# A change to a kernel

A Trainium2 kernel in raw Bass. Each change is traced through the code before it is run; then its result is given, and at the end why.

## The inputs

From the reference program:

~~~python
D_MODEL = 1024
BATCH = 1
SEQ = 256
DEPTH = 1
CHUNK = 64
Q_BLOCK = 128
DSA_HEADS = 8
DSA_HEAD_DIM = D_MODEL // DSA_HEADS
IDX_HEADS = 8
IDX_DIM = 64
IDX_TOPK_MAX = 256
GLA_HEADS = 4
GLA_DK = D_MODEL // 2 // GLA_HEADS
GLA_DV = D_MODEL // GLA_HEADS
GATE_RANK = 16
GATE_TAU = 16.0
N_EXPERTS = 32
TOP_K = 4
D_FF = D_MODEL
SWIGLU_LIMIT = 7.0
SWIGLU_ALPHA = 1.702
EXPERT_BLOCK = 128
EPS = 1e-6
IN_SIZES = (DSA_HEADS * DSA_HEAD_DIM, DSA_HEADS * DSA_HEAD_DIM, DSA_HEADS * DSA_HEAD_DIM,
            IDX_HEADS * IDX_DIM, IDX_DIM, IDX_HEADS,
            GLA_HEADS * GLA_DK, GLA_HEADS * GLA_DK, GLA_HEADS * GLA_DV, GLA_HEADS * GLA_DV,
            GATE_RANK, D_MODEL, D_MODEL)
IN_WIDTH = sum(IN_SIZES)
kernel_name = 'hybrid_dsa_gla_moe_adaln_block'
_drawn_inputs = setup_inputs
def setup_inputs(seed: int = 0) -> dict:
    key = jax.random.key(seed)
    ks = jax.random.split(key, 24)
    D = D_MODEL
    def nrm(k, shape, scale):
        return jax.random.normal(k, shape, jnp.float32) * scale
    return {
        'x': nrm(ks[0], (BATCH, SEQ, D), 1.0),
        'c': nrm(ks[1], (BATCH, D), 1.0),
        'w_ada': nrm(ks[2], (DEPTH, D, 6 * D), D ** -0.5),
        'b_ada': nrm(ks[3], (DEPTH, 6 * D), 0.02),
        'norm1_g': 1.0 + nrm(ks[4], (DEPTH, D), 0.02),
        'w_in': nrm(ks[5], (DEPTH, D, IN_WIDTH), D ** -0.5),
        'w_gate_lr': nrm(ks[6], (DEPTH, GATE_RANK, GLA_HEADS * GLA_DK), GATE_RANK ** -0.5),
        'b_gate': nrm(ks[7], (DEPTH, GLA_HEADS * GLA_DK), 0.1),
        'gla_norm_g': 1.0 + nrm(ks[8], (DEPTH, GLA_DV), 0.02),
        'w_branch_a': nrm(ks[9], (DEPTH, DSA_HEADS * DSA_HEAD_DIM, D), (DSA_HEADS * DSA_HEAD_DIM) ** -0.5),
        'w_branch_b': nrm(ks[10], (DEPTH, GLA_HEADS * GLA_DV, D), (GLA_HEADS * GLA_DV) ** -0.5),
        'w_out': nrm(ks[11], (DEPTH, D, D), D ** -0.5),
        'norm2_g': 1.0 + nrm(ks[12], (DEPTH, D), 0.02),
        'router_w': nrm(ks[13], (DEPTH, D, N_EXPERTS), D ** -0.5),
        'router_b': nrm(ks[14], (DEPTH, N_EXPERTS), 0.01),
        'w_gate_up': nrm(ks[15], (DEPTH, N_EXPERTS, D, 2 * D_FF), D ** -0.5),
        'b_gate_up': nrm(ks[16], (DEPTH, N_EXPERTS, 2 * D_FF), 0.02),
        'w_down': nrm(ks[17], (DEPTH, N_EXPERTS, D_FF, D), D_FF ** -0.5),
        'b_down': nrm(ks[18], (DEPTH, N_EXPERTS, D), 0.02),
        'final_g': 1.0 + nrm(ks[19], (D,), 0.02),
    }
def setup_inputs(seed=0):
    import zlib
    import numpy as np
    out = dict(_drawn_inputs(seed))
    spreads = {}
    factors = {'gla_norm_g': 3.889,
     'b_gate_up': 6.732,
     'b_down': 8.0,
     'final_g': 7.897,
     'router_b': 3.764}
    for name, (base, spread) in spreads.items():
        noise = np.random.default_rng([zlib.crc32(name.encode()), seed]).standard_normal(out[name].shape)
        drawn = base * np.exp(spread * noise) if base else spread * noise
        out[name] = __import__('jax').numpy.asarray(drawn.astype(out[name].dtype))
    for name, factor in factors.items():
        out[name] = (out[name] * factor).astype(out[name].dtype)
    return out
~~~

## The kernel

This version passes the check below. Parts that the changes do not touch are left out, as marked.

~~~python
import itertools
import math
from contextlib import ExitStack
import concourse.bass as bass
from concourse import mybir
F32 = mybir.dt.float32
I32 = mybir.dt.int32
BF16 = mybir.dt.bfloat16
ALU = mybir.AluOpType
ACT = mybir.ActivationFunctionType
AX = mybir.AxisListType
ds = bass.ds
P = 128
# ... lines 14 to 24 left out
SLOTS = 64
# ... lines 26 to 59 left out
def hybrid_block(nc, x, c, w_ada, b_ada, norm1_g, w_in, w_gate_lr, b_gate, gla_norm_g, w_branch_a, w_branch_b, w_out,
                 norm2_g, router_w, router_b, w_gate_up, b_gate_up, w_down, b_down, final_g, out):
    _, T, D = x.shape
    TT, KT = T // P, D // P
# ... lines 64 to 69 left out
    E = w_gate_up.shape[1]
    MAXB = E + T * TOP_K // SLOTS
# ... lines 72 to 74 left out
    col, at = {}, 0
# ... lines 76 to 84 left out
    with ExitStack() as ctx:
        KB = 1024
        base = 16512
        def sb(name, at_kb, shape, dt=F32):
            return nc.alloc_sbuf_tensor_at(name, shape, dt, offset=base + int(at_kb * KB))
        def sem(name):
            return ctx.enter_context(nc.semaphore(name))
# ... lines 92 to 145 left out
        ident = sb("ident", 194, [P, P])
# ... lines 147 to 149 left out
        before = sb("before", 195.5, [P, P])
# ... lines 151 to 155 left out
        def small(name, shape, dt=F32):
            n = 1
            for s in shape[1:]:
                n *= s
            t = sb(name, m_at[0], shape, dt)
            m_at[0] += (n * 4 + 31) // 32 * 32 / KB
            assert base + m_at[0] * KB <= 229368
            return t
        params = small("params", [P, 4 * KT + GH])
        ccol, bcol = params[:, 0:KT], params[:, KT:3 * KT]
        g1, bg = params[:, 3 * KT:4 * KT], params[:, 4 * KT:4 * KT + GH]
        csig = small("csig", [P, KT])
        gain1 = small("gain1", [P, KT])
        shift1 = small("shift1", [P, KT])
        wis = small("wis", [P, TT, IH])
        gsum = small("gsum", [P, GH, NCH])
        decay = small("decay", [P, GH, NCH])
        top8 = [small(f"top8_{i}", [P, 8]) for i in range(2)]
        mx = small("mx", [P, 24])
        nmx = small("nmx", [P, 24])
        esum = small("esum", [P, 24])
        erec = small("erec", [P, 24])
        sq = small("sq", [P, 8])
        sqe = small("sqe", [P, 8])
        root = small("root", [P, 8])
        rs = small("rs", [P, 8])
        rt_a = small("rt_a", [P, 8])
        rt_b = small("rt_b", [P, 8])
# ... lines 184 to 189 left out
        wts = sb("wts", 186, [P, TT, E])
        wts4 = sb("wts4", 187.5, [P, TT, 2, E])
        slot_id = sb("slot_id", 186.25, [P, TT, E])
        blocks = sb("blocks", 186.5, [P, E])
        blk_t = sb("blk_t", 186.75, [P, E])
        first_slot = small("first_slot", [P, TT])
        slot0 = small("slot0", [P, TT])
        steps8 = small("steps8", [P, T // SLOTS])
        over = sb("over", 188.25, [P, E, T // SLOTS])
        rpart = sb("rpart", 152, [P, T])
        table = small("table", [1, 2 * (MAXB + 1) + 2 * E + 1], I32)
        ends = [0, MAXB + 1, 2 * (MAXB + 1), 2 * (MAXB + 1) + E, 2 * (MAXB + 1) + 2 * E, 2 * (MAXB + 1) + 2 * E + 1]
        table_e, table_w, table_x, table_used, table_n = (table[0:1, a:b] for a, b in zip(ends, ends[1:]))
        sorts_row = small("sorts_row", [P, E])
        sorts_col = small("sorts_col", [3 * E, 1])
        place_of = small("place_of", [3 * E, E])
# ... lines 206 to 208 left out
        over_col = sb("over_col", 187.25, [3 * E, T // SLOTS])
# ... lines 210 to 214 left out
        blocks_col, key_col, rank_col, place_col, place16, first_col, first1, end_col = (
            sb(n, 149.375 + i / 32, [3 * E, 1]) for i, n in enumerate(
                ("blocks_col", "key_col", "rank_col", "place_col", "place16", "first_col", "first1", "end_col")))
        expert_no = small("expert_no", [3 * E, 1])
        of_block = small("of_block", [3 * E, MAXB + 1])
        primer = small("primer", [P, 14])
        iota = small("iota", [P, SLOTS])
        warm = small("warm", [P, 2])
        param_rows = sb("param_rows", 144, [4 * KT + GH, P])
        gt2q = sb("gt2q", 149.75, [P, 512])
        pick = sb("pick", 151.75, [P, TT, SLOTS], BF16)
        part = [sb(f"part{i}", at, [P, TT, D], BF16) for i, at in enumerate((120, 124, 190))]
# ... lines 227 to 229 left out
        xg = sb("xg", 128, [P, 4, P])
        gx = sb("gx", 130, [P, 512])
        gcl = sb("gcl", 132, [P, 512])
        sig = sb("sig", 134, [P, 512])
        act_t = sb("act_t", 138, [P, 512])
# ... lines 235 to 241 stand in the diff
        final = sb("final", 0, [P, TT, D])
        junk2 = sb("junk2", 132, [P, D])
        landing = [sb(f"landing{i}", at, [P, 2, 2048]) for i, at in enumerate((168, 104, 152))]
        fgl = sb("fgl", 168, [P, D])
        bank = [ctx.enter_context(nc.psum_tensor(f"bank{i}", [P, 512], F32)) for i in range(8)]
        sum_bank = [[bank[6], bank[7]], [bank[0], bank[1]]]
        gu_bank = [bank[4], bank[3]]
        x_bank, a_bank = bank[2], bank[5]
        tile_full = sem("tile_full")
        out_act = sem("out_act")
        out_dve = sem("out_dve")
        piece_in = [sem(f"piece_in{i}") for i in range(NP2)]
        x_in, wsm_in, wgl_in, late_in = (sem(n) for n in ("x_in", "wsm_in", "wgl_in", "late_in"))
        param_in, param_full, param_out = (sem(n) for n in ("param_in", "param_full", "param_out"))
        g2_in, fg_in, brow_in = sem("g2_in"), sem("fg_in"), sem("brow_in")
        modq_ready = sem("modq_ready")
        pool_step, dve_step, act_step = sem("pool_step"), sem("dve_step"), sem("act_step")
        consts_ready = sem("consts_ready")
        gain1_ready = sem("gain1_ready")
        csig_ready, silc_ready, xss_ready, xvar_ready, xroot_ready, xn_ready = (
            sem(n) for n in ("csig_ready", "silc_ready", "xss_ready", "xvar_ready", "xroot_ready", "xn_ready"))
        softp_ready, gsum_ready, gexp_ready, gdiff_ready, gdec_ready, kd_ready = (
            sem(n) for n in ("softp_ready", "gsum_ready", "gexp_ready", "gdiff_ready", "gdec_ready", "kd_ready"))
        rel_used, at_masked, s_ready = sem("rel_used"), sem("at_masked"), sem("s_ready")
        nmx_ready, exp_ready, prob_ready, gsig_ready = sem("nmx_ready"), sem("exp_ready"), sem("prob_ready"), sem("gsig_ready")
        oss_ready, ovar_ready, oroot_ready, yb_ready = (sem(n) for n in ("oss_ready", "ovar_ready", "oroot_ready", "yb_ready"))
        merged_ready, x2_ready, x2ss_ready, x2var_ready, x2root_ready, h2_ready = (
            sem(n) for n in ("merged_ready", "x2_ready", "x2ss_ready", "x2var_ready", "x2root_ready", "h2_ready"))
        ranks_ready, places_ready, wt_full, wt_out = (sem(n) for n in ("ranks_ready", "places_ready", "wt_full", "wt_out"))
        rneg_ready, rexp_ready, chosen_ready, wts_ready, tables_ready = (
            sem(n) for n in ("rneg_ready", "rexp_ready", "chosen_ready", "wts_ready", "tables_ready"))
        unit_landed = [sem(f"unit_landed{n}") for n in range(6)]
        x2_kept, x2_back = sem("x2_kept"), sem("x2_back")
        gu_in = [sem(f"gu_in{j}") for j in range(8)]
        dn_in = [sem(f"dn_in{j}") for j in range(4)]
        bgu_in, bd_in = sem("bgu_in"), sem("bd_in")
        gu_used = [sem(f"gu_used{j}") for j in range(8)]
        dn_used = [sem(f"dn_used{j}") for j in range(3)]
        bias3_ready = sem("bias3_ready")
        part_ready, left_ready, gate_ready, esel_ready, scaled_act, scaled_dve = (sem(n) for n in ("part_ready", "left_ready", "gate_ready", "esel_ready", "scaled_act", "scaled_dve"))
        sel_ready, gath_full, gx_out, gxT_full, xg_out = (
            sem(n) for n in ("sel_ready", "gath_full", "gx_out", "gxT_full", "xg_out"))
        selw_ready, selwT_full, selw_out = sem("selw_ready"), sem("selwT_full"), sem("selw_out")
        gu_full, gcl_ready, ucl_ready, sig_ready, gs_ready, act_ready = (
            sem(n) for n in ("gu_full", "gcl_ready", "ucl_ready", "sig_ready", "gs_ready", "act_ready"))
# ... lines 287 to 292 stand in the diff
        def tile(name):
            return bank[NUMBER[name] % 8]
        def wait_tile(eng, name):
            eng.wait_ge(tile_full, NUMBER[name] + 1)
        def wait_read(eng, name):
            if name.startswith("sum"):
# ... lines 299 to 303 left out
        class Steps:
            def __init__(self, eng, own):
                self.eng, self.own, self.count, self.last = eng, own, {}, None
            def __call__(self, ins, signal=None):
                signal = signal or self.own
                ins.then_inc(signal, 1)
                self.count[signal.name] = self.count.get(signal.name, 0) + 1
                self.last = (signal, self.count[signal.name])
            def settle(self):
                self.eng.wait_ge(*self.last)
        block = ctx.enter_context(nc.Block())
        @block.sync
        def _(sp):
# ... lines 317 to 324 left out
            def land(e, n):
                w, rows, r = ((w_gate_up, slice(n * 2 * P, (n + 1) * 2 * P), 2) if n < 4 else
                              (w_down, slice((n - 4) * 4 * P, (n - 3) * 4 * P), 4))
                src = w[0, e, rows, :] if isinstance(e, int) else w[0, ds(e, 1), rows, :].rearrange("a p n -> (a p) n")
                sp.dma_start(landing[n % 3][:].rearrange("p a n -> p (a n)"),
                             src.rearrange("(p r) n -> p (r n)", r=r)).then_inc(unit_landed[n], 16)
            for n, (kind, i, last) in enumerate(PIECES):
# ... lines 332 to 339 left out
                if n == 7:
                    sp.dma_start(gng[:], gla_norm_g[0:1, :].to_broadcast([P, DV])).then_inc(late_in, 16)
# ... lines 342 to 346 left out
            for j in range(8):
                user = [last for n, (_, _, last) in enumerate(PIECES) if n % NP2 == j // 2][-1]
# ... lines 349 to 356 left out
            def expert_at(place):
                return sp.value_load(table_x[0:1, place:place + 1] if isinstance(place, int) else table_x[0:1, ds(place, 1)], min_val=0, max_val=E - 1)
# ... lines 359 to 372 left out
            with sp.Fori(1, E - 1) as place:
                land_rest(place)
                expert = expert_at(sp.snap(place + 1))
# ... lines 376 to 380 left out
            sp.dma_start(fgl[:], final_g.rearrange("(a n) -> a n", a=1).to_broadcast([P, D])).then_inc(fg_in, 16)
# ... lines 382 to 390 left out
        def _(pool):
            step = Steps(pool, pool_step)
            step(nc.gpsimd.memset(ident[:], 0.0))
# ... lines 394 to 396 left out
            step(nc.gpsimd.iota(iota[:], [[1, SLOTS]], base=0, channel_multiplier=0, allow_small_or_imprecise_dtypes=True))
            step.settle()
            step(nc.gpsimd.affine_select(out=ident[:], in_=ident[:], compare_op=ALU.not_equal, fill=1.0, base=0,
                                         pattern=[[-1, P]], channel_multiplier=1))
            for q in range(4):
                v = stack[32 * q:32 * q + 32, :]
                step.settle()
                step(nc.gpsimd.affine_select(out=v, in_=v, compare_op=ALU.not_equal, fill=1.0, base=0,
                                             pattern=[[-1, 32]], channel_multiplier=1))
# ... lines 406 to 411 stand in the diff
            wait_out(pool, "AT")
            for half in range(2):
                v = AT[64 * half:64 * half + 64, :].rearrange("p (c i) -> p c i", i=CHUNK)
                step(nc.gpsimd.affine_select(out=v, in_=v, compare_op=ALU.is_ge, fill=0.0, base=0,
                                             pattern=[[0, 2 * GH], [1, CHUNK]], channel_multiplier=-1), at_masked)
            wait_tile(pool, "ya3")
            pool.dma_start(sc2g[:], norm2_g[0:1, :].to_broadcast([P, D])).then_inc(g2_in, 16)
            for part, dst in ((2, gt1), (3, sh2), (5, gt2), (4, fgb)):
                pool.dma_start(dst[:], b_ada[0:1, part * D:(part + 1) * D].to_broadcast([P, D])).then_inc(brow_in, 16)
# ... lines 421 to 426 left out
            step(nc.gpsimd.iota(steps8[:], [[SLOTS, T // SLOTS]], base=0, channel_multiplier=0,
# ... lines 428 to 430 left out
            for i in range(3):
                step(nc.gpsimd.iota(expert_no[E * i:E * (i + 1), :], [[0, 1]], base=0, channel_multiplier=1,
                                    allow_small_or_imprecise_dtypes=True))
                step.settle()
            step(nc.gpsimd.memset(sorts_row[:], float(SLOTS)))
            step(nc.gpsimd.memset(sorts_col[:], float(SLOTS)))
# ... lines 437 to 441 left out
            at = 0
            for first, n in ((3, 5), (7, 4), (5, 4), (1, 5), (2, 5), (4, 4), (6, 4), (0, 1)):
                step.settle()
                step(nc.gpsimd.iota(place_of[:, at:at + n], [[7, n]], base=first, channel_multiplier=0,
                                    allow_small_or_imprecise_dtypes=True), numbers_ready if first == 0 else None)
                at += n
            wait_out(pool, "ab7")
            pool.wait_ge(bias3_ready, 1)
            for q in range(2):
                step.settle()
                step(nc.gpsimd.tensor_copy(gt2q[64 * q:64 * q + 64, :], gt2[64 * q:64 * q + 64, 512 * q:512 * q + 512]), gate_ready)
# ... lines 453 to 456 left out
            with pool.Fori(1, E) as e:
                free = pool.value_load(table_used[0:1, ds(e, 1)], min_val=1, max_val=MAXB + 1)
# ... lines 459 to 465 left out
        def _(act):
# ... lines 467 to 473 left out
            def take(name, *ops):
                wait_tile(act, name)
                for n, (o, i, f, kw) in enumerate(ops):
# ... lines 477 to 482 left out
            step(A(params[:], bank[7][:, 0:4 * KT + GH], ACT.Copy), param_out)
# ... lines 484 to 486 left out
            for t in range(TT):
                step(A(xn[:, t, :], xs[:, t, :], ACT.Square, accum_out=sq[:, t:t + 1]), xss_ready)
            act.wait_ge(xvar_ready, 1)
            step(A(root[:, 0:TT], sqe[:, 0:TT], ACT.Sqrt), xroot_ready)
            for i in range(4):
                take(f"ada{i}", (modp[i][:], tile(f"ada{i}")[:], ACT.Copy, {}))
# ... lines 493 to 495 left out
            take("small", (kiT[0:64, :], tile("small")[0:64, 0:T], ACT.Copy, {}),
                 (kiT[64:P, :], tile("small")[0:64, 0:T], ACT.Copy, {}),
                 (wiT[:], tile("small")[64:64 + IH, 0:T], ACT.Copy, dict(scale=float(IH) ** -0.5)),
                 (lrT[:], tile("small")[96:96 + RANK, 0:T], ACT.Copy, {}))
            for i in range(2):
                take(f"qi{i}", (qiT[:, 2 * i:2 * i + 2, :].rearrange("p a b -> p (a b)"), tile(f"qi{i}")[:], ACT.Copy,
                                dict(scale=IDX_DIM ** -0.5)))
            take("wi", (wis[:].rearrange("p t h -> p (t h)"), tile("wi")[:, 0:TT * IH], ACT.Copy, {}))
# ... lines 504 to 512 left out
            def take_qk(dst, kind, i):
                take(f"{kind}{i}", (dst[:, 2 * i:2 * i + 2, :].rearrange("p a b -> p (a b)"), tile(f"{kind}{i}")[:], ACT.Copy, {}))
            def take_rows(dst, kind, i):
                cc, t = divmod(i, TT)
                take(f"{kind}{i}", (dst[:, t, 512 * cc:512 * cc + 512], tile(f"{kind}{i}")[:], ACT.Copy, {}))
            take_qk(qaT, "qa", 0)
            take_qk(qaT, "qa", 1)
            for n, name in enumerate(["sx0", "sx1", "sy0", "sy1", "sy2", "sy3"]):
# ... lines 521 to 534 left out
            for t in range(TT):
                take(f"kdT{t}", (kdt[:, t, :], tile(f"kdT{t}")[:], ACT.Copy, {}))
            take("AT", (AT[:], tile("AT")[:], ACT.Copy, {}))
# ... lines 538 to 543 left out
            def exps(g):
                n, w = (4, P) if g < 2 else (2, 2 * P)
                act.wait_ge(nmx_ready, g + 1)
                for j in range(n):
                    ins = A(prob[g % 4][:, j * w:(j + 1) * w], prob[g % 4][:, j * w:(j + 1) * w], ACT.Exp,
                            bias=nmx[:, 4 * g + j:4 * g + j + 1], accum_out=esum[:, 4 * g + j:4 * g + j + 1])
# ... lines 550 to 554 left out
            def take_probT(g):
                if g >= 4:
                    wait_tile(act, f"ya{g - 4}")
                take(f"pt{g}", (probT[g % 4][:], tile(f"pt{g}")[:], ACT.Copy, {}))
            def take_ya(i):
                t, half = divmod(i, 2)
                take(f"ya{i}", (yaT[:, 4 * half:4 * half + 4, t * P:(t + 1) * P],
                                tile(f"ya{i}")[:].rearrange("p (h q) -> p h q", h=4), ACT.Copy, {}))
# ... lines 563 to 578 left out
            for i in range(4):
                wait_tile(act, f"o{i}")
                for j in range(2):
                    step(A(ojunk[:], tile(f"o{i}")[:, j * DV:(j + 1) * DV], ACT.Square,
                           accum_out=sq[:, 2 * i + j:2 * i + j + 1]), oss_ready)
# ... lines 584 to 590 left out
            def take_T(dst, kind, i):
                t, half = divmod(i, 2)
                take(f"{kind}{i}", (dst[:, 4 * half:4 * half + 4, t * P:(t + 1) * P],
                                    tile(f"{kind}{i}")[:].rearrange("p (h q) -> p h q", h=4), ACT.Copy, {}))
# ... lines 595 to 604 left out
            step(A(warm[:, 0:1], ident[:, 0:1], ACT.Sqrt))
            def square_sum(t, cc):
                act.wait_ge(x2_ready, 2 * t + cc + 1)
                step.settle()
                step(A(junk[:, 0:512], xs[:, t, 512 * cc:512 * cc + 512], ACT.Square, accum_out=sq[:, 2 * cc + t:2 * cc + t + 1]),
# ... lines 610 to 613 left out
            def take_partial(t):
                take(f"rp{t}", (rpart[:, t * P:(t + 1) * P], tile(f"rp{t}")[:, 0:P], ACT.Copy, {}))
# ... lines 616 to 627 left out
            step(A(warm[:, 1:2], ident[:, 0:1], ACT.Exp))
# ... lines 629 to 632 left out
            step(A(gx[:], x_bank[:], ACT.Copy), gx_out)
            act.wait_ge(gxT_full, 1)
            step(A(xg[:].rearrange("p j s -> p (j s)"), x_bank[:], ACT.Copy), xg_out)
            act.wait_ge(gate_ready, 3)
            for i in range(3):
                for t in range(TT):
                    if i > 0:
                        act.wait_ge(left_ready, TT * (i - 1) + t + 1)
                    step(A(part[i][:, t, :], (left if i else h2)[:, t, :], ACT.Copy), part_ready)
            act.wait_ge(wt_full, 1)
            A(wT[:], x_bank[:, 0:P], ACT.Copy).then_inc(wt_out, 1)
            act.wait_ge(tables_ready, 1)
            nb = act.value_load(table_n, min_val=E, max_val=MAXB)
            def act_block(g1_, g2_):
                act.wait_ge(gu_full, g1_)
                A(sig[:], gu_bank[0][:], ACT.Sigmoid, scale=ALPHA).then_inc(sig_ready, 1)
                if g2_ is not None:
                    act.wait_ge(gath_full, g2_)
                    A(gx[:], x_bank[:], ACT.Copy).then_inc(gx_out, 1)
                act.wait_ge(actT_full, g1_)
                A(actT[:].rearrange("p c s -> p (c s)"), a_bank[:], ACT.Copy).then_inc(actT_out, 1)
                if g2_ is not None:
# ... lines 655 to 662 stand in the diff
            step(A(warm[:, 0:1], ident[:, 0:1], ACT.Sqrt))
            for t in range(TT):
                for q in range(2):
                    act.wait_ge(add_done, 2 * t + q + 1)
                    step.settle()
                    step(A(junk2[:, 0:512], xs[:, t, 512 * q:512 * q + 512], ACT.Square, accum_out=sq[:, 2 * q + t:2 * q + t + 1]),
# ... lines 669 to 672 left out
            for q in range(2):
                cols_ = slice(512 * q, 512 * q + 512)
                step(A(final[:, 0, cols_], weighed[:, cols_], ACT.Copy, scale=rs[:, 0:1]), scaled_act)
        @block.vector
        def _(dve):
            V = nc.vector
            step = Steps(dve, dve_step)
            def chain(ins, signal=None):
                step(ins, signal)
                step.settle()
# ... lines 683 to 694 left out
            step(V.tensor_copy(silc[:], csig[:].unsqueeze(2).to_broadcast([P, KT, 32])), silc_ready)
# ... lines 696 to 718 left out
            chain(V.scalar_tensor_tensor(z[:], z[:], 0.0, softp[:], ALU.min, ALU.subtract))
            chain(V.tensor_tensor_scan(G[:], reset[:], z[:], 0.0, ALU.mult, ALU.add))
            Gc = G[:].rearrange("p (c i) -> p c i", i=CHUNK)
            chain(V.tensor_copy(gsum[:].rearrange("p h n -> p (h n)").unsqueeze(2), Gc[:, :, CHUNK - 1:CHUNK]), gsum_ready)
            step(V.tensor_tensor(softp[:].rearrange("p (c i) -> p c i", i=CHUNK),
                                 gsum[:].rearrange("p h n -> p (h n)").unsqueeze(2).to_broadcast([P, GH * NCH, CHUNK]), Gc,
                                 ALU.subtract), gdiff_ready)
# ... lines 726 to 728 left out
            for n, (name, t, heads) in enumerate(plan):
# ... lines 730 to 733 left out
                for j, h in enumerate(heads):
# ... lines 735 to 764 left out
            def state(*numbers):
                for half, n in itertools.product(range(2), numbers):
# ... lines 767 to 770 left out
                    for j in range(2):
# ... lines 772 to 774 left out
                        signal = out_dve if j == 1 else None
                        if n == 1:
                            step(V.tensor_copy(dst, src), signal)
                        else:
                            step(V.scalar_tensor_tensor(dst, S[n - 1][:, h * DV:(h + 1) * DV], decay[:, h, n - 1:n], src,
                                                        ALU.mult, ALU.add), signal)
# ... lines 781 to 803 left out
            def gate(i):
# ... lines 805 to 809 left out
                step(V.tensor_tensor(dst, dst, gng[:].unsqueeze(1).to_broadcast([P, 2, DV]), ALU.mult))
# ... lines 811 to 892 left out
            chain(V.tensor_tensor(bgu[:], bgu[:], bias3[:], ALU.subtract))
# ... lines 894 to 897 left out
            chain(V.tensor_tensor(bgu[2 * E:3 * E, :], bgu[2 * E:3 * E, :], bias3[2 * E:3 * E, :], ALU.subtract))
# ... lines 899 to 915 left out
            take_wo(0)
            take_wo(2)
            take_sum(7)
            second_norm(0)
            take_wo(1)
            take_wo(3)
# ... lines 922 to 929 stand in the diff
            step(V.memset(lg[:, :, E:E + TOP_K], PAD))
            for t in range(TT):
                wait_tile(dve, f"rl{t}")
                chain(V.tensor_copy(lg[:, t, 0:E], tile(f"rl{t}")[:, 0:E]), out_dve)
                chain(V.max(r8[:, t, :], lg[:, t, 0:E]))
                step(V.tensor_scalar(nr8[:, t:t + 1], r8[:, t, 0:1], -1.0, None, ALU.mult), rneg_ready)
                chain(V.memset(r8[:, t, TOP_K:8], PAD))
                chain(V.match_replace(lgw[:, t, :], r8[:, t, :], lg[:, t, :], GONE))
                step(V.tensor_scalar(chosen[:, t, :, :], lgw[:, t:t + 1, 0:E].to_broadcast([P, 3, E]), GONE, None, ALU.is_equal),
# ... lines 939 to 944 left out
            for t in range(TT):
                ins = V.tensor_scalar(sel[:, t, :], iota[:], 1.0, first_slot[:, t:t + 1], ALU.add, ALU.is_equal)
            ins.then_inc(sel_ready, 1)
            counts, counts_col = tile("rt")[:, TT * E:TT * E + E], tile("rt")[0:3 * E, (TT + 1) * E:(TT + 1) * E + 1]
            chain(V.tensor_tensor(over_col[:], counts_col.to_broadcast([3 * E, T // SLOTS]), steps8[0:3 * E, :], ALU.is_gt))
            step(V.tensor_tensor(over[:], counts.unsqueeze(2).to_broadcast([P, E, T // SLOTS]),
                                 steps8[:].unsqueeze(1).to_broadcast([P, E, T // SLOTS]), ALU.is_gt))
            chain(V.tensor_reduce(blocks_col[:], over_col[:], AX.X, ALU.add))
            chain(V.tensor_reduce(blocks[:], over[:], AX.X, ALU.add))
            step(V.scalar_tensor_tensor(key_col[:], blocks_col[:], sorts_col[:], expert_no[:], ALU.mult, ALU.subtract))
            chain(V.tensor_tensor(key_row[:], blocks[:], sorts_row[:], ALU.mult))
            chain(V.tensor_tensor(key_row[:], key_row[:], iota[:, 0:E], ALU.subtract))
            step(V.tensor_scalar(blocks_w[:], ones[0:E, 0:3 * E], blocks_col[0:E, :], None, ALU.mult))
            chain(V.scalar_tensor_tensor(dump[:], key_row[0:3 * E, :], key_col[:], ones[0:3 * E, 0:E], ALU.is_gt, ALU.mult,
                                         accum_out=rank_col[:]))
            step(V.tensor_scalar(by_rank[:], iota[0:E, 0:E], rank_col[0:E, :], None, ALU.is_equal), ranks_ready)
            chain(V.scalar_tensor_tensor(dump[:], iota[0:3 * E, 0:E], rank_col[:], place_of[:], ALU.is_equal, ALU.mult,
                                         accum_out=place_col[:]))
            step(V.tensor_scalar(by_place[:], iota[0:E, 0:E], place_col[0:E, :], None, ALU.is_equal))
# ... lines 964 to 966 left out
            chain(V.scalar_tensor_tensor(dump[:], place_of[:], place_col[:], tile("br")[0:3 * E, 0:E], ALU.is_lt, ALU.mult,
                                         accum_out=first_col[:]), out_dve)
            step(V.tensor_scalar(started[:], iota[0:3 * E, 0:MAXB + 1], first_col[:], None, ALU.is_ge))
# ... lines 970 to 973 left out
            step(V.scalar_tensor_tensor(of_block[:], iota[0:3 * E, 0:MAXB + 1], end_col[:], started[:], ALU.is_lt, ALU.mult),
                 places_ready)
            for t in range(TT):
                dve.wait_ge(rexp_ready, t + 1)
                step.settle()
                chain(V.scalar_tensor_tensor(wts[:, t, :], eexp[:, t, :], 1.0, chosen[:, t, 0, :], ALU.mult, ALU.mult,
                                             accum_out=rt_a[:, t:t + 1]))
                chain(V.reciprocal(rt_b[:, t:t + 1], rt_a[:, t:t + 1]))
                chain(V.tensor_scalar(wts[:, t, :], wts[:, t, :], rt_b[:, t:t + 1], None, ALU.mult))
                step(V.tensor_copy(wts4[:, t, :, :], wts[:, t, :].unsqueeze(1).to_broadcast([P, 2, E])), wts_ready)
            chain(V.tensor_scalar(slot0[:], first_slot[:], -1.0, None, ALU.add))
            def select(e):
                for t in range(TT):
                    ins = V.tensor_scalar(pick[:, t, :], iota[:], slot_id[:, t, ds(e, 1)], None, ALU.is_equal)
# ... lines 988 to 1002 stand in the diff
                    dve.wait_ge(part_ready, TT * i + t + 1)
                    if i:
                        dve.wait_ge(left_ready, TT)
                    step(V.tensor_tensor(left[:, t, :], (left if i else h2)[:, t, :], part[i][:, t, :], ALU.subtract), left_ready)
            dve.wait_ge(gath_full, 1)
            subtract_part(0)
            for t in range(TT):
                chain(V.scalar_tensor_tensor(slot_id[:, t, :], tile("te")[:, 256:256 + E], float(SLOTS), ranks[:, t, :],
                                             ALU.mult, ALU.add), out_dve if t == 1 else None)
                chain(V.scalar_tensor_tensor(slot_id[:, t, :], slot_id[:, t, :], 1.0, chosen[:, t, 0, :], ALU.add, ALU.mult))
                chain(V.tensor_scalar(slot_id[:, t, :], slot_id[:, t, :], -1.0, None, ALU.add))
            subtract_part(1)
            dve.wait_ge(gate_ready, 3)
            nb = dve.value_load(table_n, min_val=E, max_val=MAXB)
            def activation(g1_):
                dve.wait_ge(gu_full, g1_)
                V.tensor_scalar(gu_bank[1][:], gu_bank[1][:], LIMIT + 1.0, 1.0 - LIMIT, ALU.min, ALU.max).then_inc(ucl_ready, 1)
                dve.wait_ge(sig_ready, g1_)
                V.scalar_tensor_tensor(gcl[:], gu_bank[0][:], LIMIT, sig[:], ALU.min, ALU.mult).then_inc(gs_ready, 1)
# ... lines 1022 to 1030 stand in the diff
                dve.wait_ge(gath_full, g1_)
                dve.wait_ge(selw_ready, g1_)
                V.tensor_scalar(iota[:], iota[:], float(SLOTS), None, ALU.add).then_inc(iota_ready, 1)
                dve.wait_ge(iota_ready, g1_)
                select(e)
                activation(g1_)
# ... lines 1037 to 1045 stand in the diff
                dve.wait_ge(last_full, t + 1)
                for q in range(2):
                    cols_ = slice(512 * q, 512 * q + 512)
                    step(V.tensor_tensor(xs[:, t, cols_], sum_bank[t][q][:], xs[:, t, cols_], ALU.add), add_done)
            dve.wait_ge(fg_in, 16)
            dve.wait_ge(add_done, 2 * TT)
# ... lines 1052 to 1060 left out
        def _(pe):
            M = nc.tensor.matmul
            filled = [0]
            def keep_busy(into, n):
                for _ in range(n):
                    M(into[:], bias3[:, 0:P], bias3[:, 0:512], start=True, stop=True)
# ... lines 1067 to 1078 left out
            def modulation_part(name, a):
                w = arrived("ada", a)
                ps = begin(name)
                for r in range(2):
                    for q in range(4):
                        k = 4 * r + q
                        ins = M(ps[32 * q:32 * q + 32, :], silc[:, k, :], w[:, k, :], start=(r == 0), stop=(r == 1),
                                tile_position=(0, 32 * q))
                full(ins)
            def by_feature(kind, c, src):
                w = arrived(kind, c)
                for j in range(2):
                    ps = begin(f"{kind}{2 * c + j}")
                    for f in range(2):
                        for k in range(KT):
                            a = (2 * j + f) * P
                            ins = M(ps[:, f * T:(f + 1) * T], w[:, k, a:a + P], src[:, k, :], start=(k == 0), stop=(k == KT - 1))
                    full(ins)
            def by_token(kind, c, src):
                w = arrived(kind, c)
                for t in range(TT):
                    ps = begin(f"{kind}{2 * c + t}")
                    for k in range(KT):
                        ins = M(ps[:], src[:, k, t * P:(t + 1) * P], w[:, k, :], start=(k == 0), stop=(k == KT - 1))
                    full(ins)
            def transposes(name, src, t, half):
                ps = begin(name)
                for j in range(4):
                    a = (4 * half + j) * P
                    ins = nc.tensor.transpose(ps[:, j * P:(j + 1) * P], src[:, t, a:a + P], ident[:])
# ... lines 1109 to 1111 left out
            nc.tensor.transpose(bank[7][:, 0:4 * KT + GH], param_rows[:], ident[0:4 * KT + GH, 0:4 * KT + GH]).then_inc(param_full, 1)
            pe.wait_ge(silc_ready, 1)
            def modulation_columns(ps, a, i):
                wait_out(pe, f"ada{i}")
                for f in range(4):
                    ins = M(ps[:, a + f:a + f + 1], modp[i][:, f * P:(f + 1) * P], inv32[:, 0:1], start=True, stop=True)
# ... lines 1118 to 1132 left out
            ps = begin("small")
            for k in range(KT):
# ... lines 1135 to 1139 left out
                ins = M(ps[:, 0:T], wsm[:, k, :], hT[:, k, :], start=(k == 0), stop=(k == KT - 1))
            full(ins)
            by_feature("qi", 0, hT)
            wait_out(pe, "small")
            ps = begin("wi")
            for t in range(TT):
                ins = M(ps[:, t * IH:(t + 1) * IH], wiT[:, t * P:(t + 1) * P], ident[0:IH, 0:IH], start=True, stop=True)
            full(ins)
            pe.wait_ge(wgl_in, 16)
            for i in range(2):
                ps = begin(f"z{i}")
                for j in range(2):
                    h = 2 * i + j
                    ins = M(ps[:, j * T:(j + 1) * T], wgl[:, h * P:(h + 1) * P], lrT[:], start=True, stop=True)
# ... lines 1154 to 1268 left out
            for i in range(4):
                t, half = divmod(i, 2)
                ps = begin(f"o{i}")
                for j in range(2):
                    h = 2 * half + j
                    vcols = slice(h * DV, (h + 1) * DV)
                    for n in (2 * t, 2 * t + 1):
                        r = 64 * (n % 2)
                        a = (h * 2 + n // 2) * CHUNK
                        ins = M(ps[r:r + 64, j * DV:(j + 1) * DV], AT[r:r + 64, a:a + CHUNK], vb[r:r + 64, t, vcols],
                                start=True, stop=(n == 0))
                    for n in (2 * t, 2 * t + 1):
                        r = 64 * (n % 2)
                        if n > 0:
                            ins = M(ps[r:r + 64, j * DV:(j + 1) * DV], qe[:, h, n * CHUNK:(n + 1) * CHUNK], S[n][:, vcols],
# ... lines 1284 to 1287 left out
            def add_parts(r):
                ps = begin(f"ab{r}")
                pe.wait_ge(modq_ready, r + 1)
                full(M(ps[:], ones[:], modq[r % 2][:], start=True, stop=True))
# ... lines 1292 to 1305 left out
            for t in range(TT):
                for c in range(2):
                    w = arrived("wo", c)
                    ps = begin(f"wo{2 * c + t}")
                    for k in range(KT):
                        ins = M(ps[:], mergedT[:, k, t * P:(t + 1) * P], w[:, k, :], start=(k == 0), stop=(k == KT - 1))
# ... lines 1312 to 1316 left out
            for t in range(TT):
# ... lines 1318 to 1322 left out
                for r in range(2):
                    wait_out(pe, f"hh{2 * t + r}")
                    for q in range(4):
                        k = 4 * r + q
                        ins = M(ps[32 * q:32 * q + 32, 0:P], wr[:, k, :], h2T[:, k, t * P:(t + 1) * P], start=(r == 0), stop=(r == 1))
                full(ins)
                ps = begin(f"rl{t}")
                M(ps[:, 0:E], ones[0:1, :], rb[:], start=True, stop=False)
                wait_out(pe, f"rp{t}")
                full(M(ps[:, 0:E], rpart[:, t * P:(t + 1) * P], stack[:], start=False, stop=True))
# ... lines 1333 to 1335 left out
            M(ps[:, 0:E], before[:], chosen[:, 0, 0, :], start=True, stop=True)
            M(ps[:, E:3 * E], ones[:], chosen[:, 0, 0:2, :], start=True, stop=False)
            pe.wait_ge(chosen_ready, 2)
            M(ps[:, E:2 * E], before[:], chosen[:, 1, 0, :], start=False, stop=False)
            M(ps[:, 2 * E:3 * E], ones[:], chosen[:, 1, 0, :], start=False, stop=True)
            for t in range(TT):
                ins = M(ps[0:3 * E, 3 * E:3 * E + 1], chosen[:, t, :, :].rearrange("p c e -> p (c e)"), ones[:, 0:1],
                        start=(t == 0), stop=(t == TT - 1))
            full(ins)
            def gather(into):
                for t in range(TT):
                    for q in range(2):
                        ins = M(into[64 * q:64 * q + 64, :], sel[:, t, :], h2[:, t, 512 * q:512 * q + 512],
                                start=(t == 0), stop=(t == TT - 1))
                ins.then_inc(gath_full, 1)
            def gather_transposes(into):
                for j in range(4):
                    ins = nc.tensor.transpose(into[:, j * P:(j + 1) * P],
                                              gx[:].rearrange("p (m i r) -> p m r i", m=2, r=2)[:, j // 2, j % 2, :], ident[:])
# ... lines 1355 to 1360 left out
            for t in range(TT):
                for q in range(2):
                    M(sum_bank[t][q][:], zrow[0:1, 0:P], zrow[:], start=True, stop=False)
            ps = begin("br")
            pe.wait_ge(ranks_ready, 1)
            full(M(ps[0:3 * E, 0:E], blocks_w[:], by_rank[:], start=True, stop=True))
            pe.wait_ge(gx_out, 1)
            gather_transposes(x_bank)
            def block_tables():
                ps = begin("te")
                pe.wait_ge(places_ready, 1)
                for (a, b), which, rows in zip(zip(ends, ends[1:]), (expert_no, place16, expert_no, first1, blocks_col),
                                               (of_block, of_block, by_place, by_place, ones)):
                    M(ps[0:1, a:b], which[0:E, :], rows[0:E, 0:b - a], start=True, stop=True)
                full(M(ps[:, 256:256 + E], first_w[:], ident[0:E, 0:E], start=True, stop=True))
# ... lines 1376 to 1385 stand in the diff
                    t, q = divmod(i, 2)
                    M(sum_bank[t][q][:], wT[E * i:E * (i + 1), :], bd[E * i:E * (i + 1), 512 * q:512 * q + 512], start=False, stop=False,
                      tile_position=(E * i, 0))
            def gate_up(landed, g1_, beside=()):
                pe.wait_ge(xg_out, g1_)
                pe.wait_ge(esel_ready, g1_)
                pe.wait_ge(selw_out, g1_)
                for k in range(KT):
                    pe.wait_ge(gu_in[k], landed)
                    for u in range(2):
                        for q in range(2):
                            cols_ = slice(1024 * u + 512 * q, 1024 * u + 512 * q + 512)
                            ins = M(gu_bank[u][64 * q:64 * q + 64, :], xg[:, k % 4, 64 * (k // 4):64 * (k // 4) + 64],
                                    gu_slot[k][:, cols_], start=(k == 0), stop=(k == KT - 1))
                    ins.then_inc(gu_used[k] if k < KT - 1 else gu_full, 1)
                    if k == 0:
                        for u in range(2):
                            for q in range(2):
                                cols_ = slice(1024 * u + 512 * q, 1024 * u + 512 * q + 512)
                                M(gu_bank[u][64 * q:64 * q + 64, :], esel[:], bias3[:, cols_], start=False, stop=False)
                    if k < len(beside):
                        beside[k]()
            def next_rows(g2_):
                pe.wait_ge(sel_ready, g2_)
                sources = [(t, i) for t in range(TT) for i in range(3)]
                for t, i in sources:
                    for q in range(2):
                        ins = M(x_bank[64 * q:64 * q + 64, :], pick[:, t, :], part[i][:, t, 512 * q:512 * q + 512],
                                start=(t == 0 and i == 0), stop=(t == TT - 1 and i == 2))
                        if t == 0 and i == 0 and q == 0:
# ... lines 1416 to 1427 stand in the diff
                    ins = nc.tensor.transpose(a_bank[:, j * P:(j + 1) * P], act_t[:].rearrange("p (m r) -> p r m", r=4)[:, j, :], ident[:])
                ins.then_inc(actT_full, 1)
                if g2_ is not None:
                    pe.wait_ge(gx_out, g2_)
                    gather_transposes(x_bank)
                scatter(1).then_inc(sc_full, 1)
                if g2_ is None:
                    bias_rows()
                pe.wait_ge(actT_out, g1_)
                for f in range(KT):
                    if f % 2 == 0:
                        pe.wait_ge(dn_in[f // 2], landed)
                    for q in range(2):
                        ins = M(a_bank[64 * q:64 * q + 64, :], actT[:, f % 4, 64 * (f // 4):64 * (f // 4) + 64],
                                dn_slot[f // 2][:, f % 2, 512 * q:512 * q + 512], start=(f == 0), stop=(f == KT - 1))
# ... lines 1443 to 1448 stand in the diff
            pe.wait_ge(part_ready, 3 * TT)
            wait_out(pe, "te")
            wait_out(pe, "rt")
            pe.wait_ge(wt_out, 1)
            pe.wait_ge(gate_ready, 3)
            with pe.Fori(0, pe.snap(nb - 1)) as g:
                g1_ = pe.snap(g + 1)
                g2_ = pe.snap(g + 2)
                landed = pe.value_load(table_w[0:1, ds(g, 1)], min_val=16, max_val=16 * E)
                next_rows(g2_)
                down(landed, g1_, g2_)
                landed_next = pe.value_load(table_w[0:1, ds(g + 1, 1)], min_val=16, max_val=16 * E)
# ... lines 1461 to 1469 stand in the diff
    import numpy as np
    import concourse.bacc as bacc
    from concourse.bass_utils import run_bass_kernel_spmd
    nc = bacc.Bacc("TRN2", target_bir_lowering=False, num_devices=1)
    arrays, args = {}, []
# ... lines 1475 to 1482 left out
~~~

## The check

Each version is built for the chip and then run in the instruction-level simulator with its race detector on. The run must end, and the outputs must be finite and agree with the reference within bounds. A version can fail by a data race, a semaphore race, a deadlock, NaN or inf, wrong values, a read of memory that it has not written, or a refusal by the build. The simulator fills memory that was never written with NaN and refuses most reads of bytes that still belong to an earlier tile.

## Change 1, to the kernel above

~~~diff
--- before.py
+++ after.py
@@ -235,7 +235,15 @@
         actT = sb("actT", 140, [P, 4, P])
         ysb = sb("ysb", 142, [P, 512])
         sel = sb("sel", 144, [P, TT, SLOTS])
-        selw = sb("selw", 144.5, [P, TT, 2, SLOTS])
+        chosen2 = sb("chosen2", 144.5, [P, TT, 2, SLOTS], BF16)
+        selT = sb("selT", 145, [P, T], BF16)
+        ypart = [sb(f"ypart{i}", at, [P, 512], BF16) for i, at in enumerate((136, 137, 188))]
+        wpart = sb("wpart", 187, [P, E, TT * 3], BF16)
+        wrest = sb("wrest", 186.5, [P, TT, E])
+        wtcol = small("wtcol", [P, TT * 3], BF16)
+        slot_w = small("slot_w", [P, 1])
+        slot_w3 = small("slot_w3", [P, 3])
+        ident16 = small("ident16", [P, P], BF16)
         selwT = sb("selwT", 145.5, [P, T])
         wT = sb("wT", 147, [P, P])
         esel = sb("esel", 148, [3 * E, SLOTS], BF16)
@@ -287,6 +295,8 @@
         actT_full, actT_out, y_full, y_out, sc_full = (
             sem(n) for n in ("actT_full", "actT_out", "y_full", "y_out", "sc_full"))
         numbers_ready, zrow_ready = sem("numbers_ready"), sem("zrow_ready")
+        ident16_ready, ypart_ready = sem("ident16_ready"), [sem(f"ypart{i}_ready") for i in range(3)]
+        yrest_ready = [sem(f"yrest{i}_ready") for i in range(3)]
         iota_ready, add_done, last_full = sem("iota_ready"), sem("add_done"), sem("last_full")
         fss_ready, fvar_ready, froot_ready, rs_ready, stored = (
             sem(n) for n in ("fss_ready", "fvar_ready", "froot_ready", "rs_ready", "stored"))
@@ -406,6 +416,7 @@
             step.settle()
             step(nc.gpsimd.affine_select(out=before[:], in_=ones[:], compare_op=ALU.is_gt, fill=0.0, base=0,
                                          pattern=[[1, P]], channel_multiplier=-1))
+            step(nc.gpsimd.tensor_copy(ident16[:], ident[:]), ident16_ready)
             step(nc.gpsimd.memset(reset[:], 1.0))
             step.settle()
             step(nc.gpsimd.memset(reset[:].rearrange("p (c i) -> p c i", i=CHUNK)[:, :, 0:1], 0.0), consts_ready)
@@ -655,8 +666,13 @@
                     act.wait_ge(gxT_full, g2_)
                     A(xg[:].rearrange("p j s -> p (j s)"), x_bank[:], ACT.Copy).then_inc(xg_out, 1)
                 act.wait_ge(selwT_full, g1_)
+                A(slot_w3[:], gu_bank[0][:, T:T + 3], ACT.Copy, accum_out=slot_w[:])
                 act.wait_ge(sc_full, g1_)
-                A(selwT[:], gu_bank[0][:, 0:T], ACT.Copy).then_inc(selw_out, 1)
+                A((selT if g2_ is not None else selwT)[:], gu_bank[0][:, 0:T], ACT.Copy).then_inc(selw_out, 1)
+                if g2_ is not None:
+                    for i in range(3):
+                        act.wait_ge(yrest_ready[i], g1_)
+                        A(ypart[i][:], a_bank[:], ACT.Copy).then_inc(ypart_ready[i], 1)
             with act.Fori(0, act.snap(nb - 1)) as g:
                 act_block(act.snap(g + 1), act.snap(g + 2))
             act_block(nb, None)
@@ -922,8 +938,9 @@
             second_norm(1)
             for n, s_ in enumerate(gu_used + dn_used + [y_full]):
                 step(V.memset(primer[:, n:n + 1], 0.0), s_)
-            step(V.memset(selwT[:], 0.0), selw_out)
-            step(V.memset(ysb[:], 0.0), y_out)
+            step(V.memset(selT[:], 0.0), selw_out)
+            for i in range(3):
+                step(V.memset(ypart[i][:], 0.0), ypart_ready[i])
             step(V.memset(zrow[:], 0.0), zrow_ready)
             dve.wait_ge(numbers_ready, 1)
             step(V.tensor_scalar(esel[:], ones[0:3 * E, 0:SLOTS], expert_no[:], None, ALU.is_gt), esel_ready)
@@ -988,15 +1005,18 @@
                 ins.then_inc(sel_ready, 1)
             def select_weights(e):
                 for t in range(TT):
-                    if e is None:
-                        slot, weight = slot0[:, t:t + 1], wts[:, t, 0:1]
-                    else:
-                        slot, weight = slot_id[:, t, ds(e, 1)], wts[:, t, ds(e, 1)]
-                    ins = V.tensor_scalar(selw[:, t, :, :], iota[:].unsqueeze(1).to_broadcast([P, 2, SLOTS]), slot, weight,
-                                          ALU.is_equal, ALU.mult)
-                ins.then_inc(selw_ready, 1)
+                    slot = slot0[:, t:t + 1] if e is None else slot_id[:, t, ds(e, 1)]
+                    V.tensor_scalar(chosen2[:, t, :, :], iota[:].unsqueeze(1).to_broadcast([P, 2, SLOTS]), slot, None, ALU.is_equal)
+                one = (wpart[:, 0:1, :] if e is None else wpart[:, ds(e, 1), :]).rearrange("p a b -> p (a b)")
+                V.tensor_copy(wtcol[:], one).then_inc(selw_ready, 1)
             wait_tile(dve, "te")
             chain(V.tensor_copy(table[:], tile("te")[0:1, 0:ends[5]]), tables_ready)
+            wparts = wpart[:].rearrange("p e (t i) -> p i t e", i=3)
+            chain(V.tensor_copy(wparts[:, 0, :, :], wts[:]))
+            chain(V.tensor_tensor(wrest[:], wts[:], wparts[:, 0, :, :], ALU.subtract))
+            chain(V.tensor_copy(wparts[:, 1, :, :], wrest[:]))
+            chain(V.tensor_tensor(wrest[:], wrest[:], wparts[:, 1, :, :], ALU.subtract))
+            chain(V.tensor_copy(wparts[:, 2, :, :], wrest[:]))
             select_weights(None)
             def subtract_part(i):
                 for t in range(TT):
@@ -1022,9 +1042,10 @@
                 dve.wait_ge(gs_ready, g1_)
                 dve.wait_ge(ucl_ready, g1_)
                 V.scalar_tensor_tensor(act_t[:], gcl[:], GATE_MOST, gu_bank[1][:], ALU.min, ALU.mult).then_inc(act_ready, 1)
-            def scale_y(after):
+            def scale_y(into, after, signal):
                 dve.wait_ge(y_full, after)
-                V.tensor_tensor(ysb[:], a_bank[:], gt2q[:], ALU.mult).then_inc(y_out, 1)
+                dve.wait_ge(selw_out, after)
+                V.scalar_tensor_tensor(into[:], a_bank[:], slot_w[:], gt2q[:], ALU.mult, ALU.mult).then_inc(signal, 1)
             with dve.Fori(0, dve.snap(nb - 1)) as g:
                 g1_ = dve.snap(g + 1)
                 e = dve.value_load(table_e[0:1, ds(g + 1, 1)], min_val=0, max_val=E - 1)
@@ -1037,9 +1058,12 @@
                 dve.wait_ge(selwT_full, g1_)
                 V.tensor_scalar(esel[:], ones[0:3 * E, 0:SLOTS], of_block[:, ds(g + 1, 1)], None, ALU.mult).then_inc(esel_ready, 1)
                 select_weights(e)
-                scale_y(dve.snap(g + 2))
+                scale_y(a_bank, dve.snap(g + 2), yrest_ready[0])
+                for i in range(2):
+                    dve.wait_ge(ypart_ready[i], dve.snap(g + 2))
+                    V.tensor_tensor(a_bank[:], a_bank[:], ypart[i][:], ALU.subtract).then_inc(yrest_ready[i + 1], 1)
             activation(nb)
-            scale_y(dve.snap(nb + 1))
+            scale_y(ysb, dve.snap(nb + 1), y_out)
             dve.wait_ge(gu_in[0], 16 * E)
             dve.wait_ge(x2_back, 16)
             for t in range(TT):
@@ -1376,10 +1400,16 @@
             def weight_transposes():
                 pe.wait_ge(wts_ready, TT)
                 nc.tensor.transpose(x_bank[:, 0:P], wts4[:].rearrange("p t q e -> p (t q e)"), ident[:]).then_inc(wt_full, 1)
-            def scatter(t, last=False):
+            def scatter(t):
+                for i in range(3):
+                    for q in range(2):
+                        ins = M(sum_bank[t][q][:], selT[64 * q:64 * q + 64, t * P:(t + 1) * P], ypart[i][64 * q:64 * q + 64, :],
+                                start=False, stop=False)
+                return ins
+            def scatter_last(t):
                 for q in range(2):
                     ins = M(sum_bank[t][q][:], selwT[64 * q:64 * q + 64, t * P:(t + 1) * P], ysb[64 * q:64 * q + 64, :],
-                            start=False, stop=last)
+                            start=False, stop=True)
                 return ins
             def bias_rows():
                 for i in range(4):
@@ -1416,12 +1446,14 @@
                             ins.then_inc(gu_used[KT - 1], 1)
                 ins.then_inc(gath_full, 1)
             def down(landed, g1_, g2_):
-                pe.wait_ge(y_out, g1_)
+                pe.wait_ge(ypart_ready[2], g1_)
                 scatter(0)
                 pe.wait_ge(gs_ready, g1_)
                 pe.wait_ge(selw_ready, g1_)
                 for t in range(TT):
-                    ins = nc.tensor.transpose(gu_bank[0][:, t * P:(t + 1) * P], selw[:, t, :, :].rearrange("p a s -> p (a s)"), ident[:])
+                    M(gu_bank[0][:, t * P:(t + 1) * P], chosen2[:, t, :, :].rearrange("p a s -> p (a s)"), ident16[:], start=True, stop=True)
+                    ins = M(gu_bank[0][:, T:T + 3], chosen2[:, t, :, :].rearrange("p a s -> p (a s)"), wtcol[:, 3 * t:3 * t + 3],
+                            start=(t == 0), stop=(t == TT - 1))
                 ins.then_inc(selwT_full, 1)
                 pe.wait_ge(act_ready, g1_)
                 for j in range(4):
@@ -1443,6 +1475,7 @@
                     if f % 2 == 1:
                         ins.then_inc(dn_used[f // 2] if f < KT - 1 else y_full, 1)
             wait_out(pe, "br")
+            pe.wait_ge(ident16_ready, 1)
             gate_up(16, 1, (block_tables, weight_transposes))
             pe.wait_ge(tables_ready, 1)
             nb = pe.value_load(table_n, min_val=E, max_val=MAXB)
@@ -1461,9 +1494,9 @@
                 gate_up(landed_next, g2_)
             down(16 * E, nb, None)
             pe.wait_ge(selw_out, pe.snap(nb + 1))
-            pe.wait_ge(y_out, pe.snap(nb + 1))
-            scatter(0, last=True).then_inc(last_full, 1)
-            scatter(1, last=True).then_inc(last_full, 1)
+            pe.wait_ge(y_out, 1)
+            scatter_last(0).then_inc(last_full, 1)
+            scatter_last(1).then_inc(last_full, 1)
 _INS = ['x', 'c', 'w_ada', 'b_ada', 'norm1_g', 'w_in', 'w_gate_lr', 'b_gate', 'gla_norm_g', 'w_branch_a', 'w_branch_b',
         'w_out', 'norm2_g', 'router_w', 'router_b', 'w_gate_up', 'b_gate_up', 'w_down', 'b_down', 'final_g']
 def kernel(**inputs):
~~~

### Trace

**Step 1. The hunks in order.**
- Allocations: `selw` goes. New are `chosen2` (bf16, 144.5), `selT` (bf16, 145), `ypart` (136, 137, 188), `wpart` (187), `wrest` (186.5), and the smalls `wtcol`, `slot_w`, `slot_w3`, `ident16`.
- Semaphores: `ident16_ready`, `ypart_ready[0..2]`, `yrest_ready[0..2]`.
- Pool: copies `ident` to `ident16`.
- ACT block: reads `gu_bank[0][:, T:T+3]` with `accum_out=slot_w`, writes `selT` or `selwT`, and makes three `ypart` copies from `a_bank`.
- DVE primers: memsets of `selT` and the `ypart` buffers replace those of `selwT` and `ysb`.
- DVE: `select_weights` writes `chosen2` and `wtcol`; `wpart` is built in three terms.
- DVE: `scale_y` takes a destination and scales by `slot_w`; two subtractions rewrite `a_bank` in place.
- PE: `scatter` runs over three parts, and `scatter_last` is added.
- PE `down`: waits on `ypart_ready[2]`; the transposes become matmuls with `ident16`; a weight column group goes to columns 256 to 258 of `gu_bank[0]`.
- PE tail: `ident16_ready` wait, `y_out` wait of 1.

**Step 2. Fixed SBUF places.** `chosen2` is 2·2·64·2 = 512 bytes, 144.5 to 145. `selT` is 512 bytes, to 145.5, where `selwT` starts. `ypart[0]` and `ypart[1]` fill 136 to 138, between `sig` (134 to 136) and `act_t` (138). `wpart` is 32·6·2 = 384 bytes, 187 to 187.375, clear of `wts4` at 187.5 but over `over_col` at 187.25. `over_col` is last read in the printed code by the `blocks_col` reduce on DVE, which is chained before `wpart` is written. `wrest` (256 bytes) covers `blocks`, last read for `key_row`, also chained. The small tensors add 32+32+32+512 bytes; their pool's start is left out, so the total cannot be formed.

**Step 3. Does `over` spoil `ypart[2]`?** `over` is 512 bytes at 188.25, inside `ypart[2]` (188 to 189), and it is written after the primer memset. The first `scatter(0)` and `scatter(1)` therefore read bytes of fp32 0.0 or 1.0 as bf16, all finite. `selT` is zero then, so each product is 0. Order: PE passes `next_rows(g2_)` with `sel_ready` at 2, which DVE raises in its loop after the `over` reduce. Nothing wrong arrives in the sums.

**Step 4. `wpart` and its selection.** The chain writes bf16(wts), then the rest, then the rest of that, each settled. `select_weights(None)` takes expert 0, as the removed `wts[:, t, 0:1]` did. `wtcol` holds (t, i), and PE reads `wtcol[:, 3*t:3*t+3]`. `selw_ready` sits on the last of three DVE instructions; PE waits for `g1_`. Rewriting `chosen2` and `wtcol` follows DVE's `selwT_full` wait, which stands before `select_weights(e)`. That reuse is ordered.

**Step 5. Counts of the y chain.** Each `ypart_ready[i]` is 1 after the memset. At g=0, PE waits for 1, DVE waits `y_full` ≥ 2 (primer plus block) and `selw_out` ≥ 2 (primer plus ACT), then raises `yrest_ready[0]` to 1. ACT waits for 1, copies, `ypart_ready[0]` becomes 2. DVE waits for 2, subtracts, `yrest_ready[1]` becomes 1, and so on until `ypart_ready[2]` is 2. At g=1, PE's `down` waits for 2. At a middle g=10 the waits are 11 on `yrest_ready` and 12 on `ypart_ready`, both met by the same turn. In the last block, PE needs `ypart_ready[2]` ≥ nb, given by nb−1 turns plus the primer. `y_out` reaches 1 only from the final `scale_y`, which is what PE waits for.

**Step 6. Is there a cycle?** ACT's ypart copies wait for DVE, DVE waits for `y_full`, and `y_full` needs `actT_out`, issued earlier by ACT. Between `y_full` and the next `down` PE runs `gate_up`, whose waits on `selw_out`, `xg_out` and `esel_ready` are for counts raised before the ypart stage, and `next_rows`, whose `sel_ready` DVE raises after it without needing PE in between. No cycle results.

**Step 7. Do banks collide?** `a_bank` alternates between ACT and DVE under the counts above, and PE's next write to it follows `ypart_ready[2]`. ACT's early read of `gu_bank[0][:, T:T+3]` comes after `selwT_full`; PE's next write there waits on `selw_out`, attached to a later ACT instruction on a strict FIFO queue. DVE finished reading the bank before PE's `gs_ready` wait passed. `selT` is rewritten after `sc_full`, hence after both scatters.

**Step 8. Operand rules.** `scale_y` has one PSUM tensor, one SBUF tensor and a [P,1] scalar. Its PSUM output is fp32. The subtractions likewise take one PSUM input. The bf16 matmuls pair bf16 with bf16, and `ident16` has its own wait before the first use. The `sum_bank` writes of `scatter` and `scatter_last` keep row half q with bank q. Nothing here is refused by a stated rule.

**Step 9. Does the weight column accumulate over t?** The lines in `down`, all writing bank `gu_bank[0]` on 128 partitions, run thus:
- t=0: `M(gu_bank[0][:, t * P:(t + 1) * P], ..., start=True, stop=True)` clears the bank's bits and writes columns 0 to 127.
- t=0: the column matmul with `start=(t == 0)`, true, clears the bits again and writes columns 256 to 258 with tile 0's weights, setting their bits.
- t=1: the selection matmul, again `start=True`, writes columns 128 to 255. Does its clear reach columns 256 to 258? The Trainium skill's PSUM page says that a first matmul clears bits over the whole 2 KiB bank on every quadrant written, whichever bytes it writes. So bits of 256 to 258 are cleared; data stay.
- t=1: the column matmul with `start=False` finds clear bits and overwrites with tile 1's weights.

Tile 0's share is lost in every block, since the group for columns 256 to 258 is open across the t=1 clear. The selection columns survive because only bits are cleared and nothing accumulates onto them.

**Step 10. What follows.** ACT sums the three columns into `slot_w`. A slot filled by a token of rows 0 to 127 has a zero column in `chosen2[:, 1]`, so its `slot_w` is 0; slots of tile 1 tokens are right. `scale_y` multiplies y by `slot_w`, so for the first 128 tokens the experts' products vanish and only `bias_rows` remains of the expert term. All values stay finite. PE order makes this certain on every schedule, and the first and last blocks share the code.

**Step 11. Weighing.** The counts, reuse orders and printed placements hold. The accumulation across `start=True` in one bank fails each time and removes the gated expert output of half the tokens, far beyond rounding. The forecast is finite wrong values in output rows 0 to 127; the residual doubt is the left-out allocations.

Verdict before the run: it gives wrong values (chance of passing: 3 in 100).

### Result

The version read memory that it had not written, or went out of bounds.

~~~text
RuntimeError: Attempt to read data for sbuf tensor ypart2_224 (id: 181) accessed memory that's potentially conflicting with
  - over_175 (line 89, 
~~~

## Trying a fix

The message says a read of `ypart2` met bytes that conflict with `over`; it is cut after `over_175 (line 89, `, so further names may be missing. `ypart[2]` takes 188 to 189 and `over`, 32·4·4 = 512 bytes, takes 188.25 to 188.75. DVE clears `ypart[2]` among the primers, then writes `over` from `counts`. The first `scatter(0)` reads `ypart[2]` before ACT has filled it. The change's place 188 with its early memset sets this off. The clear must follow the last use of those bytes. Before DVE's loop the tables are finished, and PE's first `down` already waits on that loop through `next_rows`; a new address would rest on left-out placements. Separately, step 9's bank clear drops tile 0's weights; both selection matmuls must precede the column group.

~~~diff
--- before.py
+++ after.py
@@ -940,5 +940,5 @@
                 step(V.memset(primer[:, n:n + 1], 0.0), s_)
             step(V.memset(selT[:], 0.0), selw_out)
-            for i in range(3):
+            for i in range(2):
                 step(V.memset(ypart[i][:], 0.0), ypart_ready[i])
             step(V.memset(zrow[:], 0.0), zrow_ready)
@@ -1033,4 +1033,5 @@
                 chain(V.tensor_scalar(slot_id[:, t, :], slot_id[:, t, :], -1.0, None, ALU.add))
             subtract_part(1)
+            step(V.memset(ypart[2][:], 0.0), ypart_ready[2])
             dve.wait_ge(gate_ready, 3)
             nb = dve.value_load(table_n, min_val=E, max_val=MAXB)
@@ -1453,4 +1454,5 @@
                 for t in range(TT):
                     M(gu_bank[0][:, t * P:(t + 1) * P], chosen2[:, t, :, :].rearrange("p a s -> p (a s)"), ident16[:], start=True, stop=True)
+                for t in range(TT):
                     ins = M(gu_bank[0][:, T:T + 3], chosen2[:, t, :, :].rearrange("p a s -> p (a s)"), wtcol[:, 3 * t:3 * t + 3],
                             start=(t == 0), stop=(t == TT - 1))
~~~

The late memset gives `ypart[2]` its bytes after `over` is dead and still makes its count 1 before PE's first wait, so every later count stands. With both selection matmuls first, only the t=0 column matmul clears the bank, and t=1 adds to its bits. The selection data stay. The remaining risks are a left-out tensor over 136 to 138 or 188 to 189, and a race at `slot_w`, whose signal rides on a later ACT instruction. Chance of passing: 80 in 100.

The patched version passed the check.

The run confirms that the three hunks together pass; none was tested alone, and the patched version was not run on a chip. The late memset cures the read: `ypart[2]` holds its own zeros. No part of the change is lost. "a new address would rest on left-out placements" overstates: the bytes of `selwT`, 145.5 to 146.5, are printed and free until the last block. "only the t=0 column matmul clears" holds only after the selection matmuls, which also clear.

## Why change 1 failed

The deciding rule is the check's own: most reads of bytes that still belong to another tile are refused, this one among them. Before the change the first scatter read `ysb`, cleared at 142 to 144, which `over` does not touch.

For this fault only the checker objects. By the code, `over` holds fp32 0.0 or 1.0, finite when read as bf16, and the first `selT` is zero, so the products are 0.

The trace in hindsight. Step 3 went wrong. It found the overlap, the order and the first read correctly, then closed on "all finite" and zero products. It assumed that harmless values satisfy the check, which also judges whose bytes are read. The two addresses, the memset before the write of `over`, and `pe.wait_ge(ypart_ready[2], g1_)` met by that memset were enough to forecast a refused read before any run.

Step 11 then ranked the PSUM fault alone. Its claim that the printed placements hold is false, and so the doubt did not rest on the left-out allocations alone. The reasoning of step 9 agrees with the PSUM page. The simulator stopped earlier, so no run shows the effect of that fault alone. The patched version does not have it, since both selection matmuls come before the weight column group opens. The counts of step 5 recompute correctly.

To carry over. When a change places a buffer at a fixed address and primes it early, list every tensor written over those bytes between the priming and the first read; this check refuses most such reads, even if the values are multiplied by zero.
